# A change to a kernel

A Trainium2 kernel in raw Bass. Each change is traced through the code before it is run; then its result is given, and at the end why.

## The inputs

From the reference program:

~~~python
D_MODEL = 1024
BATCH = 1
SEQ = 256
DEPTH = 1
N_DIFF_HEADS = 8
DIFF_HEAD_DIM = 64
DIFF_V_DIM = 2 * DIFF_HEAD_DIM
DIFF_WIDTH = N_DIFF_HEADS * DIFF_V_DIM
POOL_WINDOWS = (2, 4, 8, 16)
N_POOL_GROUPS = len(POOL_WINDOWS)
POOL_GROUP_DIM = 128
POOL_WIDTH = N_POOL_GROUPS * POOL_GROUP_DIM
N_BRANCHES = 2
IN_COLS = 3 * DIFF_WIDTH + POOL_WIDTH + N_BRANCHES * D_MODEL
ROPE_THETA = 500000.0
ROT_DIM = DIFF_HEAD_DIM // 4
Q_BLOCK = 128
N_EXPERTS = 32
TOP_K = 4
D_FF_EXPERT = D_MODEL
SWIGLU_ALPHA = 1.702
SWIGLU_LIMIT = 7.0
NORM_EPS = 1e-6
SUBLN_EPS = 1e-5
N_MOD = 6
NEG_BIG = -1e30
kernel_name = "hybrid_diffattn_pool_moe_block"
_drawn_inputs = setup_inputs
def setup_inputs(seed: int = 0) -> dict:
    key = jax.random.key(seed)
    ks = jax.random.split(key, 26)
    L, D, E, F = DEPTH, D_MODEL, N_EXPERTS, D_FF_EXPERT
    def nrm(k, shape, s):
        return jax.random.normal(k, shape, jnp.float32) * s
    x = nrm(ks[0], (BATCH, SEQ, D), 1.0)
    c = nrm(ks[1], (BATCH, D), 1.0)
    positions = (jax.random.randint(ks[2], (BATCH, 1), 0, 1024) + jnp.arange(SEQ)[None, :]).astype(jnp.int32)
    return {
        "x": x,
        "c": c,
        "positions": positions,
        "w_ada": nrm(ks[3], (L, D, N_MOD * D), D ** -0.5),
        "b_ada": nrm(ks[4], (L, N_MOD * D), 0.01),
        "g_pre_mix": 1.0 + nrm(ks[5], (L, D), 0.05),
        "w_in": nrm(ks[6], (L, D, IN_COLS), D ** -0.5),
        "lambda_q1": nrm(ks[7], (L, DIFF_HEAD_DIM), 0.1),
        "lambda_k1": nrm(ks[8], (L, DIFF_HEAD_DIM), 0.1),
        "lambda_q2": nrm(ks[9], (L, DIFF_HEAD_DIM), 0.1),
        "lambda_k2": nrm(ks[10], (L, DIFF_HEAD_DIM), 0.1),
        "g_subln": 1.0 + nrm(ks[11], (L, DIFF_V_DIM), 0.05),
        "w_pool": nrm(ks[12], (L, N_POOL_GROUPS, POOL_GROUP_DIM, POOL_GROUP_DIM), POOL_GROUP_DIM ** -0.5),
        "pool_scale": 1.0 + nrm(ks[13], (L, POOL_WIDTH), 0.1),
        "w_proj_a": nrm(ks[14], (L, DIFF_WIDTH, D), DIFF_WIDTH ** -0.5),
        "w_proj_b": nrm(ks[15], (L, POOL_WIDTH, D), POOL_WIDTH ** -0.5),
        "w_out": nrm(ks[16], (L, D, D), D ** -0.5),
        "g_post_mix": 1.0 + nrm(ks[17], (L, D), 0.05),
        "g_pre_ffn": 1.0 + nrm(ks[18], (L, D), 0.05),
        "w_router": nrm(ks[19], (L, D, E), D ** -0.5),
        "b_router": nrm(ks[20], (L, E), 0.01),
        "w_exp1": nrm(ks[21], (L, E, D, 2 * F), D ** -0.5),
        "b_exp1": nrm(ks[22], (L, E, 2 * F), 0.01),
        "w_exp2": nrm(ks[23], (L, E, F, D), F ** -0.5),
        "b_exp2": nrm(ks[24], (L, E, D), 0.01),
        "g_post_ffn": 1.0 + nrm(ks[25], (L, D), 0.05),
    }
def setup_inputs(seed=0):
    import zlib
    import numpy as np
    out = dict(_drawn_inputs(seed))
    spreads = {}
    factors = {'lambda_k1': 64.832,
     'lambda_q2': 3.535,
     'lambda_k2': 12.501,
     'b_router': 3.191,
     'b_exp1': 8.0,
     'b_exp2': 8.0,
     'lambda_q1': 18.384}
    for name, (base, spread) in spreads.items():
        noise = np.random.default_rng([zlib.crc32(name.encode()), seed]).standard_normal(out[name].shape)
        drawn = base * np.exp(spread * noise) if base else spread * noise
        out[name] = __import__('jax').numpy.asarray(drawn.astype(out[name].dtype))
    for name, factor in factors.items():
        out[name] = (out[name] * factor).astype(out[name].dtype)
    return out
~~~

## The kernel

This version passes the check below. Parts that the changes do not touch are left out, as marked.

~~~python
from contextlib import ExitStack
import numpy as np
import concourse.bass as bass
from concourse import mybir
F32 = mybir.dt.float32
I32 = mybir.dt.int32
F32R = mybir.dt.float32r
BF16 = mybir.dt.bfloat16
ALU = mybir.AluOpType
ACT = mybir.ActivationFunctionType
AX = mybir.AxisListType
P = 128
D = 1024
T = 256
NT = T // P
KD = D // P
# ... lines 17 to 25 left out
E = 32
# ... lines 27 to 36 left out
IN_COLS = 3 * D + POOL_W + 2 * D
PI = float(np.float32(np.pi))
SLOTS = 128
MAX_ROUNDS = T // SLOTS
# ... lines 41 to 48 stand in the diff
C_TRI = C_MASK + 2 * P
# ... lines 50 to 66 left out
        for tt in range(NT):
            bands[:, tt, g] = band[tt * P:(tt + 1) * P]
    return bands
ADA_COLS = [0, 1, 2, 3]
# ... lines 71 to 73 left out
N_IN = IN_COLS // COLS
CHUNKS = ([("ada", b) for b in ADA_COLS] + [("in", b) for b in range(N_IN)]
# ... lines 76 to 81 stand in the diff
KH = KD // 2
HALF_CHUNK = KH * COLS
HI_RING, LO_RING = 4, 3
# ... lines 85 to 97 stand in the diff
R_GSUB = R_PS + NG
# ... lines 99 to 101 left out
def turn_parts():
    rest, parts = 2 * np.pi, []
    for bits in (10, 10, 24):
        scale = 2.0 ** (bits - 1 - np.floor(np.log2(rest)))
# ... lines 106 to 109 left out
def block_kernel(nc, A, out):
    w_ada, w_in = A["w_ada"][0], A["w_in"][0]
    w1, w2 = A["w_exp1"][0], A["w_exp2"][0]
    with ExitStack() as ctx:
        def sb(name, shape, dt=F32):
            return ctx.enter_context(nc.sbuf_tensor(name, shape, dt))
        def sem(name):
            return ctx.enter_context(nc.semaphore(name))
        ring = sb("ring", [P, NSLOT, SLOT])
        x = sb("x", [P, NT, D])
        consts = sb("consts", [P, C_COLS])
        gt = sb("gt", [P, 2, D])
        ones = sb("ones", [P, P])
# ... lines 123 to 133 stand in the diff
        ex = sb("ex", [P, NT, E])
        comb = sb("comb", [P, NT, E])
        combT = sb("combT", [E, T])
# ... lines 137 to 144 left out
        onehot = sb("onehot", [P, NT, SLOTS], BF16)
# ... lines 146 to 152 stand in the diff
            u = pre("u", [P, NT, POOL_W])
            gates = pre("gates", [P, NT, 2 * D])
            rows = pre("rows", [R_ALL, P])
            colsT = pre("colsT", [P, R_ALL])
# ... lines 157 to 166 left out
            gsub = pre("gsub", [P, 1])
# ... lines 168 to 176 left out
            ss_h = pre("ss_h", [P, NT, H])
            wr = pre("wr", [P, KD, E])
            br = pre("br", [P, E])
            top8 = pre("top8", [P, NT, 8])
# ... lines 181 to 186 stand in the diff
        xe_lo = sb("xe_lo", [P, KD, SLOTS], F32R)
# ... lines 188 to 194 left out
        ye_lo = sb("ye_lo", [P, D], F32R)
# ... lines 196 to 201 left out
        def bank(b):
            return ps[b - 4][:, :] if b >= 4 else ps_s[b // 2][:, b % 2, :]
# ... lines 204 to 207 left out
        mg = qk_flat[:, NT * D:2 * NT * D].rearrange("p (a b) -> p a b", a=NT)
        h2 = mg
# ... lines 210 to 229 stand in the diff
        x_loaded = sem("x_loaded")
# ... lines 231 to 240 left out
        trig_ready = sem("trig_ready")
# ... lines 242 to 248 stand in the diff
        qkT_ready = sem("qkT_ready")
        gpost_loaded = sem("gpost_loaded")
        b2_loaded = sem("b2_loaded")
# ... lines 252 to 263 left out
        pv_done = sem("pv_done")
# ... lines 265 to 276 stand in the diff
        mT_ready = sem("mT_ready")
# ... lines 278 to 300 left out
        zeroed = sem("zeroed")
# ... lines 302 to 304 left out
        lo_ready = sem("lo_ready")
# ... lines 306 to 317 left out
        sel_ready = sem("sel_ready")
# ... lines 319 to 331 left out
        def _(sp):
            def source(kind, b):
                if kind == "ada":
                    return w_ada[:, b * COLS:(b + 1) * COLS].rearrange("(k p) n -> p k n", p=P)
                if kind == "in":
                    return w_in[:, b * COLS:(b + 1) * COLS].rearrange("(k p) n -> p k n", p=P)
                if kind == "pa":
                    return A["w_proj_a"][0][:, b * COLS:(b + 1) * COLS].rearrange("(k p) n -> p k n", p=P)
                if kind == "pb":
                    return A["w_proj_b"][0].rearrange("(k p) n -> p k n", p=P)
# ... lines 342 to 355 stand in the diff
                    sp.wait_ge(out_done, NT + b + 1)
            def load_expert(e, j):
                if j < W1_CHUNKS:
                    src = w1[bass.ds(e, 1), :, j * COLS:(j + 1) * COLS]
                else:
                    src = w2[bass.ds(e, 1), :, (j - W1_CHUNKS) * COLS:(j - W1_CHUNKS + 1) * COLS]
                sp.dma_start(raw_chunk(j).rearrange("p (k n) -> p k n", n=COLS), src.rearrange("a (k p) n -> p (a k) n", p=P)).then_inc(chunk_loaded[j], 16)
# ... lines 363 to 370 left out
            ):
                sp.dma_start(dst, src).then_inc(rows_loaded, 16)
            def load(n):
                kind, b = CHUNKS[n]
# ... lines 375 to 382 stand in the diff
            for tt in range(NT):
                sp.dma_start(x[:, tt, :], A["x"][0, tt * P:(tt + 1) * P, :]).then_inc(x_loaded, 16)
            for n in range(1, 6):
                load(n)
            for part in range(PARTS):
                sp.dma_start(b1raw[part * E:(part + 1) * E, :], A["b_exp1"][0]).then_inc(b1_loaded, 16)
# ... lines 389 to 393 left out
            ):
                sp.dma_start(dst, src).then_inc(head_loaded, 16)
            for dst, src in (
# ... lines 397 to 400 left out
                (wpool, A["w_pool"][0].rearrange("g c d -> c g d")),
                (bands, A["pool_bands"]),
            ):
                sp.dma_start(dst, src).then_inc(vec_loaded, 16)
# ... lines 405 to 421 stand in the diff
                sp.dma_start(out[0, tt * P:(tt + 1) * P, :], y_sb[:, tt, :]).then_inc(stored, 16)
            sp.wait_ge(stored, 16 * NT)
# ... lines 424 to 432 stand in the diff
                        at = kk * T + tt * P
                        last = nc.tensor.transpose(bank(b)[:, at:at + P],
                                                   src[:, tt, (2 * group + kk) * P:(2 * group + kk + 1) * P], ident)
                last.then_inc(done, 1)
            def product(dst, lhs, rhs, k_tiles):
                for k in range(k_tiles):
                    last = nc.tensor.matmul(dst, lhs(k), rhs(k), start=(k == 0), stop=(k == k_tiles - 1))
# ... lines 440 to 445 stand in the diff
            for n in range(len(ADA_COLS)):
                wait_chunk(n)
                modulation(n, bank(n)).then_inc(mod_done, 1)
                if n == 1:
# ... lines 450 to 467 stand in the diff
                    pe.wait_ge(qkT_ready, j - 3)
                turn(qk, qk_turned, j, 4 + j % 4)
            pe.wait_ge(z_copied, Z_EARLY * NT)
# ... lines 471 to 483 left out
            def scores(i):
# ... lines 485 to 488 left out
                for c in range(2):
                    last = nc.tensor.matmul(ps_s[i % 2][:, c, 0:n], qkT[c * DH:(c + 1) * DH, h, tt * P:(tt + 1) * P],
# ... lines 491 to 508 stand in the diff
                    pe.wait_ge(attT_ready, i)
# ... lines 510 to 531 left out
            fill(UNITS - 1)
            pe.wait_ge(o_normed, NT)
            for j in range(4):
# ... lines 535 to 548 stand in the diff
                product(bank(4 + i), lambda g: yT[:, g, tt * P:(tt + 1) * P],
                        lambda g: chunk(n, NG)[:, g, half * COLS:(half + 1) * COLS], NG).then_inc(proj_b_done, 1)
            for j in range(4):
                pe.wait_ge(mg_ready, 2 * NT)
                turn(mg, m_turned, j, 4 + j)
            pe.wait_ge(mT_ready, 4)
            for i in range(2 * NT):
# ... lines 556 to 558 left out
                product(bank(i), lambda k: hT[:, k, tt * P:(tt + 1) * P], lambda k: chunk(m)[:, k, :],
                        KD).then_inc(out_done, 1)
# ... lines 561 to 563 left out
            pe.wait_ge(h2T_ready, KD)
# ... lines 565 to 597 left out
            def chunk_product(j, n, hi, lo, e):
                dst = bank(4 + j % 2)[:, :]
# ... lines 600 to 602 left out
                for half in range(2):
                    unit = 2 * j + half
                    pe.wait_ge(lo_ready, n * HALVES + (unit + 1))
# ... lines 606 to 608 left out
                    for kk in range(KH):
                        k = half * KH + kk
                        w_h = w_hi[:, unit % HI_RING, kk * COLS:(kk + 1) * COLS]
                        w_l = w_lo[:, unit % LO_RING, kk * COLS:(kk + 1) * COLS]
# ... lines 613 to 625 left out
            def scatter(last_one):
                for i in range(2 * NT):
                    tt, half = i // 2, i % 2
                    for part in (ye_hi, ye_lo):
                        last = nc.tensor.matmul(bank(i)[:, :], selT[:, tt * P:(tt + 1) * P],
                                                part[:, half * COLS:(half + 1) * COLS], start=False,
                                                stop=last_one and part is ye_lo, skip_group_check=True)
                last.then_inc(scattered, 1)
# ... lines 634 to 640 left out
            pe.wait_ge(b2_loaded, 16)
# ... lines 642 to 649 left out
            def item(n, ahead):
# ... lines 651 to 653 left out
                for j in range(W1_CHUNKS):
# ... lines 655 to 659 left out
                    if j == 1:
# ... lines 661 to 663 left out
                        for part in range(PARTS):
                            for tt in range(NT):
                                last = nc.tensor.matmul(bank(7)[:, T:T + 1], onehot[:, tt, :], cp[:, tt, part, bass.ds(e, 1)],
                                                        start=(part == 0 and tt == 0),
                                                        stop=(part == PARTS - 1 and tt == NT - 1))
                        last.then_inc(sel_turned, 1)
                    if j >= 1:
# ... lines 671 to 682 stand in the diff
                        pe.wait_ge(aT_hi_ready, n * 2 + 1)
# ... lines 684 to 691 left out
            pe.wait_ge(sel_ready, last_item + 2)
            scatter(True)
        @block.scalar
        def _(act):
            def copy(dst, src):
# ... lines 697 to 714 stand in the diff
            for r, gain in enumerate(("g_post_mix", "g_post_ffn")):
                act.dma_start(gpost[:, r, :], A[gain].broadcast_to((P, D))).then_inc(gpost_loaded, 16)
            for j in range(2):
                act.wait_ge(pool_done, j + 1)
                copy(dT[:, 2 * j:2 * j + 2, :], bank(j)[:, :]).then_inc(pool_copied, 1)
            act.wait_ge(lam_sums, 1)
            nc.scalar.activation(lam[:, 2:4], lam[:, 0:2], ACT.Exp).then_inc(lam_exp, 1)
            def exponents(i):
                n = (i % NT + 1) * P
                act.wait_ge(bias_ready, i + 1)
                for c in range(2):
                    last = nc.scalar.activation(sm[:, i % 2, c, 0:n], sm[:, i % 2, c, 0:n], ACT.Exp,
                                                bias=nbias[:, i % 2, c:c + 1], scale=SCALE,
                                                accum_out=rsum[:, i % 2, c:c + 1])
                    last.then_inc(exp_ready, 1)
            for i in range(UNITS + 2):
# ... lines 731 to 739 stand in the diff
                    act.wait_ge(att_turned, j + 1)
                    if j >= 2:
                        act.wait_ge(pv_done, j - 1)
                    copy(attT[:, j % 2, 0:n, :], bank(4)[:, 0:n * P]).then_inc(attT_ready, 1)
                if i >= 2:
                    j = i - 2
                    h, tt = j // NT, j % NT
                    act.wait_ge(pv_done, j + 1)
# ... lines 748 to 759 stand in the diff
            for i in range(2 * NT):
# ... lines 761 to 768 stand in the diff
                                     bias=negtop[:, tt:tt + 1]).then_inc(ex_ready, 1)
            def first_part(j):
                act.wait_ge(h2_back, j + 1)
                copy(hp[:, 0, :, 2 * j * P:(2 * j + 2) * P], bank(j)[:, :].rearrange("p (t c) -> p t c", t=NT)
# ... lines 773 to 782 left out
            copy(combT[:, :], bank(4)[0:E, 0:T]).then_inc(combT_ready, 1)
            def rounded_weights(unit, n):
                j, half = unit // 2, unit % 2
                if half == 0:
                    if j < CH:
                        act.wait_ge(chunk_loaded[j], n * 16 + 16)
                    else:
                        act.wait_ge(chunk_loaded[j - CH], n * 16 + 32)
                if unit >= HI_RING:
                    act.wait_ge(half_done, n * HALVES + (unit - HI_RING + 1))
                nc.scalar.activation(w_hi[:, unit % HI_RING, :],
                                     raw_chunk(j)[:, half * HALF_CHUNK:(half + 1) * HALF_CHUNK],
                                     ACT.Copy).then_inc(hi_ready, 1)
            def rounded_tokens(count, half):
                act.wait_ge(gathered, count)
                copy(xe_hi[:, half * KH:(half + 1) * KH, :], bank(6 + half)[:, :]).then_inc(xe_hi_ready, 1)
# ... lines 799 to 806 left out
            def item(n, ahead):
                def sigmoid(j):
                    act.wait_ge(gate_ready, n * W1_CHUNKS + (j + 1))
                    nc.scalar.activation(sg[:, :], zg[:, :], ACT.Sigmoid, scale=ALPHA).then_inc(sig_ready, 1)
# ... lines 811 to 814 left out
                for j in range(CH):
# ... lines 816 to 820 left out
                    if j == 1:
                        act.wait_ge(sel_turned, n + 1)
                        copy(wslot[:, :], bank(7)[:, T:T + 1])
                        copy(sel_next[:, :], bank(7)[:, 0:T]).then_inc(sel_copied, 1)
                        act.wait_ge(sel_copied, n + 1)
                    if j == 2:
                        act.wait_ge(a_turned, n * 2 + 1)
                        copy(aT_hi[:, 0:FB // 2, :], bank(6)[:, :]).then_inc(aT_hi_ready, 1)
                    if j == 3:
                        act.wait_ge(a_turned, n * 2 + 2)
                        copy(aT_hi[:, FB // 2:FB, :], bank(7)[:, :]).then_inc(aT_hi_ready, 1)
                        if ahead:
                            rounded_tokens(n * 2 + 3, 0)
                    if j == W1_CHUNKS:
                        act.wait_ge(scattered, n + 1)
                        copy(selT[:, :], sel_next[:, :]).then_inc(sel_ready, 1)
                    if j >= W1_CHUNKS:
                        half = j - W1_CHUNKS
                        act.wait_ge(half_done, n * HALVES + (2 * j + 2))
                        nc.scalar.activation(ye_hi[:, half * COLS:(half + 1) * COLS], bank(4 + half)[:, :], ACT.Copy,
                                             scale=wslot[:, 0:1]).then_inc(ye_hi_ready, 1)
# ... lines 842 to 853 left out
        def _(dve):
# ... lines 855 to 888 left out
            def modulation(at, cols, bias, gain):
                step(nc.vector.tensor_tensor(mod[:, at:at + 2, :], cols, colsT[:, bias:bias + 2 * KD], ALU.add))
                step(nc.vector.scalar_tensor_tensor(mod[:, at + 1, :], mod[:, at + 1, :], 1.0,
                                                    colsT[:, gain:gain + KD], ALU.add, ALU.mult))
# ... lines 893 to 903 left out
            for n in range(len(ADA_COLS)):
                dve.wait_ge(mod_done, n + 1)
# ... lines 906 to 911 stand in the diff
            freq = consts[:, C_FREQ:C_FREQ + HALF]
# ... lines 913 to 923 left out
            step(nc.vector.tensor_tensor(a1, a1, a2, ALU.add))
# ... lines 925 to 930 stand in the diff
                t1, t2 = t[:, :, 0:HALF], t[:, :, HALF:ROT]
# ... lines 932 to 935 left out
                step(nc.vector.tensor_tensor(rope_tmp[:, 3], t1, sin, ALU.mult))
# ... lines 937 to 942 stand in the diff
                    last = nc.vector.tensor_scalar(yT[:, g, :], bank(2 + j)[:, (g % 2) * T:(g % 2 + 1) * T],
# ... lines 944 to 964 left out
            def combine(i):
# ... lines 966 to 971 left out
                nc.vector.scalar_tensor_tensor(sm[:, b, 0, 0:n], sm[:, b, 0, 0:n], rinv[:, b, 0:1],
# ... lines 973 to 979 stand in the diff
                    row_to_columns(src, mod2[:, 4 * j:4 * j + 4]).then_inc(fill_dve, 1)
                    dve.wait_ge(fill_dve, i + 1 - FILL_ACT)
# ... lines 982 to 989 left out
            for i in range(UNITS + 1):
                if i < UNITS:
# ... lines 992 to 997 stand in the diff
            inverse_rms(ss_h[:, :, :].rearrange("p t h -> p (t h)"), DV, SUB_EPS)
# ... lines 999 to 1001 left out
                                        ).then_inc(o_normed, 1)
# ... lines 1003 to 1012 stand in the diff
                half, tt = i // NT, i % NT
                dve.wait_ge(proj_b_done, i + 1)
                step(nc.vector.tensor_tensor(junk[:, 0:COLS], bank(4 + i)[:, :],
                                             gates[:, tt, D + half * COLS:D + (half + 1) * COLS], ALU.mult))
                part = mg[:, tt, half * COLS:(half + 1) * COLS]
                nc.vector.tensor_tensor(part, part, junk[:, 0:COLS], ALU.add).then_inc(mg_ready, 1)
                dve.wait_ge(mg_ready, i + 1)
# ... lines 1020 to 1085 left out
            def first_rest(j):
                cols = slice(2 * j * P, (2 * j + 2) * P)
                dve.wait_ge(h2_part1, j + 1)
                nc.vector.tensor_tensor(h2_rests[:, j % 2, :].rearrange("p (t c) -> p t c", t=NT),
                                        bank(j)[:, :].rearrange("p (t c) -> p t c", t=NT), hp[:, 0, :, cols],
                                        ALU.subtract).then_inc(h2_rest, 1)
            def third_part(j):
# ... lines 1093 to 1095 left out
                nc.vector.tensor_tensor(hp[:, 2, :, cols], h2_rests[:, j % 2, :].rearrange("p (t c) -> p t c", t=NT),
                                        hp[:, 1, :, cols], ALU.subtract).then_inc(h2_ready, 1)
# ... lines 1098 to 1111 left out
            nc.vector.memset(st[:, 13:14], 0.0).then_inc(sel_ready, 1)
            dve.wait_ge(ye_lo_ready, 2)
            dve.wait_ge(sel_ready, 1)
            last_item = dve.value_load(last_i[0:1, 0:1], min_val=E - 1, max_val=ITEMS - 2)
            def rest_weights(unit, n):
                j, half = unit // 2, unit % 2
                if unit >= LO_RING:
                    dve.wait_ge(half_done, n * HALVES + (unit - LO_RING + 1))
                dve.wait_ge(hi_ready, n * HALVES + (unit + 1))
                nc.vector.tensor_tensor(w_lo[:, unit % LO_RING, :],
                                        raw_chunk(j)[:, half * HALF_CHUNK:(half + 1) * HALF_CHUNK],
                                        w_hi[:, unit % HI_RING, :].bitcast(F32), ALU.subtract).then_inc(lo_ready, 1)
# ... lines 1124 to 1132 left out
            def item(n, ahead):
# ... lines 1134 to 1136 left out
                def clamp(j):
                    dve.wait_ge(half_done, n * HALVES + (2 * j + 2))
# ... lines 1139 to 1141 left out
                    nc.vector.tensor_scalar(zg[:, :], z[:, 0:COLS:2], LIMIT, None, ALU.min).then_inc(gate_ready, 1)
# ... lines 1143 to 1152 left out
                def rest_activations(half):
                    dve.wait_ge(aT_hi_ready, n * 2 + (half + 1))
                    blocks = slice(half * FB // 2, (half + 1) * FB // 2)
                    nc.vector.tensor_tensor(aT_lo[:, blocks, :], bank(6 + half)[:, :], aT_hi[:, blocks, :].bitcast(F32),
                                            ALU.subtract).then_inc(aT_lo_ready, 1)
                def rest_results(half):
                    dve.wait_ge(ye_hi_ready, n * 2 + (half + 1))
                    own = slice(half * COLS, (half + 1) * COLS)
                    nc.vector.scalar_tensor_tensor(ye_lo[:, own], bank(4 + half)[:, :], wslot[:, 0:1],
                                                   ye_hi[:, own].bitcast(F32), ALU.mult, ALU.subtract
                                                   ).then_inc(ye_lo_ready, 1)
# ... lines 1164 to 1166 left out
                for j in range(CH):
# ... lines 1168 to 1185 left out
                    elif j == W1_CHUNKS:
# ... lines 1187 to 1195 stand in the diff
            with dve.Fori(0, last_item) as n:
# ... lines 1197 to 1206 left out
        def _(pool):
# ... lines 1208 to 1212 left out
            pool.wait_ge(b1_loaded, 16 * PARTS)
            step(nc.gpsimd.tensor_copy(b1p[:, :], b1raw))
            for part in range(1, PARTS):
                own = slice(part * E, (part + 1) * E)
                for _ in range(part):
                    step(nc.gpsimd.tensor_tensor(b1raw[own, :], b1raw[own, :], b1p[own, :], ALU.subtract))
                    step(nc.gpsimd.tensor_copy(b1p[own, :], b1raw[own, :]))
            nc.gpsimd.memset(pool_mark[:, :], 0.0).then_inc(b1_ready, 1)
            pool.wait_ge(rows_loaded, 16 * 7)
# ... lines 1222 to 1227 stand in the diff
            nc.gpsimd.memset(ye_hi[:, :].bitcast(F32), 0.0).then_inc(zeroed, 1)
# ... lines 1229 to 1248 left out
~~~

## The check

Each version is built for the chip and then run in the instruction-level simulator with its race detector on. The run must end, and the outputs must be finite and agree with the reference within bounds. A version can fail by a data race, a semaphore race, a deadlock, NaN or inf, wrong values, a read of memory that it has not written, or a refusal by the build. The simulator fills memory that was never written with NaN and refuses most reads of bytes that still belong to an earlier tile.

## Change 1, to the kernel above

~~~diff
--- before.py
+++ after.py
@@ -41,8 +41,7 @@
 assert MAX_ROUNDS == 2
 ITEMS = E + TOPK * T // SLOTS + 1
 COLS = 512
-NSLOT = 4
-RAW_SLOTS = 3
+NSLOT = 3
 SLOT = KD * COLS
 C_IDENT = 0
 C_MASK = C_IDENT + P
@@ -76,6 +75,11 @@
           + [("ada", b) for b in ADA_GATE1 + ADA_COLS2 + ADA_GATE2]
           + [("pa", 0), ("pa", 1), ("pb", 0), ("out", 0), ("out", 1)])
 NPRE = len(CHUNKS)
+FIRST_SLOT = -NPRE % NSLOT
+SPLIT = [n for n, (kind, _) in enumerate(CHUNKS) if kind in ("in", "pa")]
+QUARTERS = 4
+QUARTER = SLOT // QUARTERS
+Q_RING = 3
 W1_CHUNKS = 4
 W2_CHUNKS = 2
 CH = W1_CHUNKS + W2_CHUNKS
@@ -85,13 +89,15 @@
 HALVES = 2 * CH
 PARTS = 3
 Z_EARLY = 7
-FILLS = ([(("in", b), tt) for b in range(Z_EARLY, N_IN) for tt in range(NT)]
+FILLS = ([(("in", b), half) for b in range(Z_EARLY, N_IN) for half in range(2)]
          + [(("ada", b), None) for b in ADA_GATE1 + ADA_COLS2 + ADA_GATE2])
 FILL_CHUNKS = {c for c, _ in FILLS}
 FILL_LAST = {c: f for f, (c, _) in enumerate(FILLS)}
 FILL_ACT = NT * (N_IN - Z_EARLY)
 UNITS = H * NT
-assert len(FILLS) == UNITS
+PA_QUARTER = QUARTERS * N_IN
+ALL_QUARTERS = PA_QUARTER + 2 * QUARTERS
+assert len(FILLS) == UNITS and NT == 2
 R_BADA, R_C = 0, 48
 R_GPM, R_GPF = R_C + KD, R_C + 2 * KD
 R_PS = R_C + 3 * KD
@@ -123,11 +129,10 @@
         st = sb("st", [P, 16])
         root = sb("root", [P, 3, NT * H])
         b1p = sb("b1p", [PARTS * E, 2 * FF], BF16)
-        pick = sb("pick", [PARTS * E, E, P], BF16)
         pick1 = sb("pick1", [PARTS * E, E])
         ident_b = sb("ident_b", [P, P], BF16)
-        hp = sb("hp", [P, PARTS, NT, D], BF16)
         cp = sb("cp", [P, NT, PARTS, E], BF16)
+        b2 = sb("b2", [E, D])
         posm = sb("posm", [P, NT, E])
         logit = sb("logit", [P, NT, E + 8])
         mask = sb("mask", [P, NT, E])
@@ -146,7 +151,11 @@
         def pre(name, shape, dt=F32):
             return before.enter_context(nc.sbuf_tensor(name, shape, dt))
         with ExitStack() as before:
+            p_lo_ring = pre("p_lo", [P, Q_RING, QUARTER], F32R)
+            p_hi_ring = pre("p_hi", [P, Q_RING, QUARTER], F32R)
             hT = pre("hT", [P, KD, T])
+            hT_hi = pre("hT_hi", [P, KD, T], F32R)
+            hT_lo = pre("hT_lo", [P, KD, T], F32R)
             qk = pre("qk", [P, NT, 2 * D])
             qkT = pre("qkT", [P, 2 * H, T])
             v = pre("v", [P, NT, D])
@@ -181,6 +190,8 @@
             repl = pre("repl", [P, NT, E + 8])
             negtop = pre("negtop", [P, NT])
             wsum = pre("wsum", [P, NT])
+        hp = sb("hp", [P, PARTS, NT, D], BF16)
+        pick = sb("pick", [PARTS * E, E, P], BF16)
         w_hi = sb("w_hi", [P, HI_RING, HALF_CHUNK], F32R)
         w_lo = sb("w_lo", [P, LO_RING, HALF_CHUNK], F32R)
         xe_hi = sb("xe_hi", [P, KD, SLOTS], F32R)
@@ -210,20 +221,20 @@
         gpost = mg
         qkT_flat = qkT[:, :, :].rearrange("p a b -> p (a b)")
         squares = qkT_flat[:, 0:2 * NT * COLS].rearrange("p (a b) -> p a b", a=2 * NT)
-        oT = qkT[:, 0:KD, :]
+        oT_hi, oT_lo = hT_hi, hT_lo
+        p_hi, p_lo = ([ring_[:, i, :] for i in range(Q_RING)] for ring_ in (p_hi_ring, p_lo_ring))
         g_flat = gates[:, :, :].rearrange("p a b -> p (a b)")
         dT = g_flat[:, 0:NG * T].rearrange("p (g t) -> p g t", g=NG)
         b1raw = v[:, :, :].rearrange("p a b -> p (a b)")[0:PARTS * E, :]
         wpool = g_flat[:, 1536:2048].rearrange("p (g d) -> p g d", g=NG)
         bands = g_flat[:, 2048:4096].rearrange("p (a g t) -> p a g t", a=NT, g=NG)
         yT = u[:, :, :].rearrange("p a b -> p (a b)").rearrange("p (g t) -> p g t", g=NG)
-        b2 = g_flat[0:E, 3072:4096]
         h2_rests = junk[:, :].rearrange("p (a b) -> p a b", a=2)
         y_sb = ring[:, 0, 0:NT * D].rearrange("p (a b) -> p a b", a=NT)
         y_junk = ring[:, 1, 0:D]
         ident = consts[:, C_IDENT:C_IDENT + P]
         def raw_chunk(j):
-            return ring[:, j % RAW_SLOTS, :]
+            return ring[:, j % NSLOT, :]
         chunk_loaded = [sem(f"chunk{j}_loaded") for j in range(CH)]
         slot_loaded = [sem(f"slot{s}_loaded") for s in range(NSLOT)]
         rows_loaded = sem("rows_loaded")
@@ -242,7 +253,13 @@
         xn_ready = sem("xn_ready")
         x_turned = sem("x_turned")
         hT_ready = sem("hT_ready")
-        z_done = sem("z_done")
+        hT_hi_ready = sem("hT_hi_ready")
+        hT_lo_ready = sem("hT_lo_ready")
+        quarter_rounded = sem("quarter_rounded")
+        quarter_split = sem("quarter_split")
+        quarter_done = sem("quarter_done")
+        oT_hi_ready = sem("oT_hi_ready")
+        oT_lo_ready = sem("oT_lo_ready")
         z_copied = sem("z_copied")
         roped = sem("roped")
         qk_turned = sem("qk_turned")
@@ -265,12 +282,10 @@
         o_copied = sem("o_copied")
         o_normed = sem("o_normed")
         o_turned = sem("o_turned")
-        oT_ready = sem("oT_ready")
         fill_done = sem("fill_done")
         fill_act = sem("fill_act")
         fill_dve = sem("fill_dve")
         gates_ready = sem("gates_ready")
-        proj_a_done = sem("proj_a_done")
         proj_b_done = sem("proj_b_done")
         mg_ready = sem("mg_ready")
         m_turned = sem("m_turned")
@@ -342,14 +357,12 @@
                 return A["w_out"][0][:, b * COLS:(b + 1) * COLS].rearrange("(k p) n -> p k n", p=P)
             def wait_used(n):
                 kind, b = CHUNKS[n]
-                if kind == "ada" and b in ADA_COLS:
+                if n in SPLIT:
+                    sp.wait_ge(quarter_split, QUARTERS * (SPLIT.index(n) + 1))
+                elif kind == "ada" and b in ADA_COLS:
                     sp.wait_ge(mod_done, b + 1)
-                elif kind == "in" and b < Z_EARLY:
-                    sp.wait_ge(z_done, NT * (b + 1))
-                elif (kind, b) in FILL_CHUNKS:
-                    sp.wait_ge(fill_done, FILL_LAST[(kind, b)] + 1)
-                elif kind == "pa":
-                    sp.wait_ge(proj_a_done, NT * (b + 1))
+                elif kind == "ada":
+                    sp.wait_ge(fill_done, FILL_LAST[(kind, b)] + 1 - FILL_ACT)
                 elif kind == "pb":
                     sp.wait_ge(proj_b_done, 2 * NT)
                 else:
@@ -375,8 +388,8 @@
                 if n >= NSLOT:
                     wait_used(n - NSLOT)
                 shape = KD if kind != "pb" else NG
-                dst = ring[:, n % NSLOT, :].rearrange("p (k n) -> p k n", k=shape)
-                sp.dma_start(dst, source(kind, b)).then_inc(slot_loaded[n % NSLOT], 16)
+                dst = ring[:, (n + FIRST_SLOT) % NSLOT, :].rearrange("p (k n) -> p k n", k=shape)
+                sp.dma_start(dst, source(kind, b)).then_inc(slot_loaded[(n + FIRST_SLOT) % NSLOT], 16)
             load(0)
             sp.dma_start(pos_i[:, :], A["positions"].rearrange("a (t p) -> (a p) t", p=P),
                          allow_slow_non_contiguous=True).then_inc(pos_loaded, 16)
@@ -405,17 +418,17 @@
             for n in range(6, NPRE):
                 load(n)
             for j in range(CH):
-                if j < RAW_SLOTS:
+                if j < NSLOT:
                     wait_used(NPRE - NSLOT + j)
                 else:
-                    sp.wait_ge(lo_ready, 2 * (j - RAW_SLOTS + 1))
+                    sp.wait_ge(lo_ready, 2 * (j - NSLOT + 1))
                 load_expert(0, j)
             sp.wait_ge(items_ready, 1)
             last_item = sp.value_load(last_i[0:1, 0:1], min_val=E - 1, max_val=ITEMS - 2)
             with sp.Fori(0, last_item) as n:
                 e = sp.value_load(item_e_i[0:1, bass.ds(n + 1, 1)], min_val=0, max_val=E - 1)
                 for j in range(CH):
-                    sp.wait_ge(lo_ready, n * HALVES + 2 * (CH + j - RAW_SLOTS + 1))
+                    sp.wait_ge(lo_ready, n * HALVES + 2 * (CH + j - NSLOT + 1))
                     load_expert(e, j)
             for tt in range(NT):
                 sp.wait_ge(y_ready, tt + 1)
@@ -424,9 +437,9 @@
         @block.tensor
         def _(pe):
             def chunk(n, k=KD):
-                return ring[:, n % NSLOT, :].rearrange("p (k n) -> p k n", k=k)
+                return ring[:, (n + FIRST_SLOT) % NSLOT, :].rearrange("p (k n) -> p k n", k=k)
             def wait_chunk(n):
-                pe.wait_ge(slot_loaded[n % NSLOT], 16 * (n // NSLOT + 1))
+                pe.wait_ge(slot_loaded[(n + FIRST_SLOT) % NSLOT], 16 * sum((m - n) % NSLOT == 0 for m in range(n + 1)))
             def turn(src, done, group, b):
                 for kk in range(2):
                     for tt in range(NT):
@@ -440,6 +453,18 @@
                 return last
             def modulation(n, dst):
                 return product(dst, lambda k: silu_rep[:, k, :], lambda k: chunk(n)[:, k, :], KD)
+            def split_quarter(q, hi, lo, dst):
+                quarter = q % QUARTERS
+                pe.wait_ge(quarter_split, q + 1)
+                for tt in range(NT):
+                    rows_of = slice(tt * P, (tt + 1) * P)
+                    for kk in range(2):
+                        k = 2 * quarter + kk
+                        w_h, w_l = (part[q % Q_RING][:, kk * COLS:(kk + 1) * COLS] for part in (p_hi, p_lo))
+                        nc.tensor.matmul(dst(tt), hi[:, k, rows_of], w_h, start=(k == 0), stop=False)
+                        nc.tensor.matmul(dst(tt), hi[:, k, rows_of], w_l, start=False, stop=False)
+                        last = nc.tensor.matmul(dst(tt), lo[:, k, rows_of], w_h, start=False, stop=(k == KD - 1))
+                last.then_inc(quarter_done, 1)
             pe.wait_ge(rows_loaded, 16 * 7)
             nc.tensor.transpose(bank(0)[:, 0:R_ALL], rows[:, :], ident[0:R_ALL, 0:R_ALL]).then_inc(rows_turned, 1)
             pe.wait_ge(silu_ready, 1)
@@ -450,18 +475,13 @@
                     for j in range(4):
                         pe.wait_ge(xn_ready, NT)
                         turn(xn, x_turned, j, 4 + j)
-            for i in range(Z_EARLY * NT):
-                b, tt = i // NT, i % NT
-                n = len(ADA_COLS) + b
-                wait_chunk(n)
-                if i >= 4:
-                    pe.wait_ge(z_copied, i - 3)
-                for k in range(KD):
-                    if i == 0:
-                        pe.wait_ge(hT_ready, k + 1)
-                    last = nc.tensor.matmul(bank(i % 4), hT[:, k, tt * P:(tt + 1) * P], chunk(n)[:, k, :],
-                                            start=(k == 0), stop=(k == KD - 1))
-                last.then_inc(z_done, 1)
+            for c in range(Z_EARLY):
+                for quarter in range(QUARTERS):
+                    if c == 0:
+                        pe.wait_ge(hT_lo_ready, quarter + 1)
+                    if c >= 2 and quarter == 0:
+                        pe.wait_ge(z_copied, NT * (c - 1))
+                    split_quarter(QUARTERS * c + quarter, hT_hi, hT_lo, lambda tt: bank(2 * (c % 2) + tt))
             for j in range(8):
                 pe.wait_ge(roped, NT)
                 if j >= 4:
@@ -491,18 +511,20 @@
                                             qkT[c * DH:(c + 1) * DH, H + h, 0:n], start=True, stop=True)
                 last.then_inc(scores_done, 1)
             def fill(f):
-                (c, tt), dst = FILLS[f], bank(6 + f % 2)
+                c, half = FILLS[f]
+                if half is not None:
+                    if f % 2 == 0 and f >= 2:
+                        pe.wait_ge(fill_act, f)
+                    for quarter in range(2 * half, 2 * half + 2):
+                        split_quarter(QUARTERS * (Z_EARLY + f // 2) + quarter, hT_hi, hT_lo, lambda tt: bank(6 + tt))
+                    return
                 n = CHUNKS.index(c)
                 wait_chunk(n)
-                if 2 <= f < FILL_ACT + 2:
-                    pe.wait_ge(fill_act, f - 1)
-                elif f >= FILL_ACT + 2:
+                if f < FILL_ACT + 2:
+                    pe.wait_ge(fill_act, FILL_ACT)
+                else:
                     pe.wait_ge(fill_dve, f - 1 - FILL_ACT)
-                if c[0] == "in":
-                    last = product(dst, lambda k: hT[:, k, tt * P:(tt + 1) * P], lambda k: chunk(n)[:, k, :], KD)
-                else:
-                    last = modulation(n, dst)
-                last.then_inc(fill_done, 1)
+                modulation(n, bank(6 + f % 2)).then_inc(fill_done, 1)
             def turn_probs(i):
                 pe.wait_ge(att_ready, i + 1)
                 if i >= 1:
@@ -535,14 +557,14 @@
                 if j == 3:
                     pe.wait_ge(fill_dve, UNITS - FILL_ACT)
                 turn(o, o_turned, j, 4 + j)
+            for half in range(2):
+                for quarter in range(QUARTERS):
+                    if half == 0:
+                        pe.wait_ge(oT_lo_ready, quarter + 1)
+                    elif quarter == 0:
+                        pe.wait_ge(oT_lo_ready, QUARTERS)
+                    split_quarter(PA_QUARTER + QUARTERS * half + quarter, oT_hi, oT_lo, lambda tt: bank(2 * half + tt))
             n = CHUNKS.index(("pb", 0))
-            pe.wait_ge(oT_ready, 4)
-            for i in range(2 * NT):
-                half, tt = i // NT, i % NT
-                m = CHUNKS.index(("pa", half))
-                wait_chunk(m)
-                product(bank(i), lambda k: oT[:, k, tt * P:(tt + 1) * P], lambda k: chunk(m)[:, k, :],
-                        KD).then_inc(proj_a_done, 1)
             wait_chunk(n)
             for i in range(2 * NT):
                 half, tt = i // NT, i % NT
@@ -671,12 +693,12 @@
                         if j == 3:
                             pe.wait_ge(sel_copied, n + 1)
                         turn_activations(j - 1, n)
+                pe.wait_ge(sel_ready, n + 1)
+                scatter(False)
                 if ahead:
                     pe.wait_ge(aT_hi_ready, n * 2 + 1)
                     pe.wait_ge(aT_lo_ready, n * 2 + 1)
                     gather(n + 2, 0)
-                pe.wait_ge(sel_ready, n + 1)
-                scatter(False)
                 for j in range(W1_CHUNKS, CH):
                     pe.wait_ge(l1_used, n * W1_CHUNKS + (j - 1))
                     if j == W1_CHUNKS:
@@ -697,18 +719,34 @@
                 return nc.scalar.activation(dst, src, ACT.Copy)
             act.wait_ge(cols_ready, 1)
             nc.scalar.activation(sig_c[:, :], colsT[:, R_C:R_C + KD], ACT.Sigmoid).then_inc(csig_ready, 1)
+            def rounded_quarter(q):
+                n = SPLIT[q // QUARTERS]
+                if q % QUARTERS == 0:
+                    act.wait_ge(slot_loaded[(n + FIRST_SLOT) % NSLOT],
+                                16 * sum((m - n) % NSLOT == 0 for m in range(n + 1)))
+                if q >= Q_RING:
+                    act.wait_ge(quarter_done, q - Q_RING + 1)
+                own = slice(q % QUARTERS * QUARTER, (q % QUARTERS + 1) * QUARTER)
+                copy(p_hi[q % Q_RING], ring[:, (n + FIRST_SLOT) % NSLOT, own]).then_inc(quarter_rounded, 1)
+            for j in range(4):
+                act.wait_ge(hT_ready, 2 * j + 2)
+                copy(hT_hi[:, 2 * j:2 * j + 2, :], hT[:, 2 * j:2 * j + 2, :]).then_inc(hT_hi_ready, 1)
+                if j < Q_RING:
+                    rounded_quarter(j)
             act.wait_ge(ang_ready, 1)
             nc.scalar.activation(cs[:, :, :, :], ang[:, 0:2, :, :], ACT.Sin).then_inc(trig_ready, 1)
-            for i in range(Z_EARLY * NT):
-                b, tt = i // NT, i % NT
-                act.wait_ge(z_done, i + 1)
-                if i == 4 * NT:
+            for b in range(Z_EARLY):
+                for q in range(QUARTERS * b + Q_RING, QUARTERS * (b + 1) + Q_RING):
+                    rounded_quarter(q)
+                act.wait_ge(quarter_done, QUARTERS * (b + 1))
+                if b == 4:
                     act.wait_ge(b1_ready, 1)
-                if i == 0:
+                if b == 0:
                     act.wait_ge(x_turned, 4)
-                dst = (qk[:, tt, b * COLS:(b + 1) * COLS] if b < 4 else
-                       v[:, tt, (b - 4) * COLS:(b - 3) * COLS] if b < 6 else u[:, tt, :])
-                copy(dst, bank(i % 4)[:, :]).then_inc(z_copied, 1)
+                for tt in range(NT):
+                    dst = (qk[:, tt, b * COLS:(b + 1) * COLS] if b < 4 else
+                           v[:, tt, (b - 4) * COLS:(b - 3) * COLS] if b < 6 else u[:, tt, :])
+                    copy(dst, bank(2 * (b % 2) + tt)).then_inc(z_copied, 1)
             for j in range(8):
                 act.wait_ge(qk_turned, j + 1)
                 copy(qkT[:, 2 * j:2 * j + 2, :], bank(4 + j % 4)[:, :]).then_inc(qkT_ready, 1)
@@ -731,9 +769,14 @@
                 if i < UNITS:
                     exponents(i)
                 if i < FILL_ACT:
-                    b, tt = FILLS[i][0][1] - Z_EARLY, FILLS[i][1]
-                    act.wait_ge(fill_done, i + 1)
-                    copy(gates[:, tt, b * COLS:(b + 1) * COLS], bank(6 + i % 2)[:, :]).then_inc(fill_act, 1)
+                    first = QUARTERS * Z_EARLY + 2 * i + Q_RING
+                    for q in range(first, min(first + 2, PA_QUARTER)):
+                        rounded_quarter(q)
+                    if i % 2:
+                        b = i // 2
+                        act.wait_ge(quarter_done, QUARTERS * (Z_EARLY + b + 1))
+                        for tt in range(NT):
+                            copy(gates[:, tt, b * COLS:(b + 1) * COLS], bank(6 + tt)).then_inc(fill_act, 1)
                 if 1 <= i <= UNITS:
                     j = i - 1
                     n = j % NT + 1
@@ -748,12 +791,17 @@
                     nc.scalar.activation(o_sq[:, j % 2, :], bank(5)[:, 0:DV], ACT.Square,
                                          accum_out=ss_h[:, tt, h:h + 1])
                     copy(o[:, tt, h * DV:(h + 1) * DV], bank(5)[:, 0:DV]).then_inc(o_copied, 1)
-            for tt in range(NT):
-                nc.scalar.activation(gates[:, tt, :], gates[:, tt, :], ACT.Sigmoid).then_inc(gates_ready, 1)
+            for q in range(PA_QUARTER, PA_QUARTER + Q_RING):
+                rounded_quarter(q)
             for j in range(4):
                 act.wait_ge(o_turned, j + 1)
-                nc.scalar.activation(oT[:, 2 * j:2 * j + 2, :], bank(4 + j)[:, :], ACT.Copy,
-                                     scale=gsub[:, 0:1]).then_inc(oT_ready, 1)
+                nc.scalar.activation(oT_hi[:, 2 * j:2 * j + 2, :], bank(4 + j)[:, :], ACT.Copy,
+                                     scale=gsub[:, 0:1]).then_inc(oT_hi_ready, 1)
+            rounded_quarter(PA_QUARTER + Q_RING)
+            for tt in range(NT):
+                nc.scalar.activation(gates[:, tt, :], gates[:, tt, :], ACT.Sigmoid).then_inc(gates_ready, 1)
+            for q in range(PA_QUARTER + Q_RING + 1, ALL_QUARTERS):
+                rounded_quarter(q)
             for j in range(4):
                 act.wait_ge(m_turned, j + 1)
                 copy(hT[:, 2 * j:2 * j + 2, :], bank(4 + j)[:, :]).then_inc(mT_ready, 1)
@@ -761,8 +809,7 @@
                 act.wait_ge(out_done, i + 1)
                 nc.scalar.activation(squares[:, i, :], bank(i)[:, :], ACT.Square,
                                      accum_out=out_ss[:, i:i + 1]).then_inc(out_squared, 1)
-            act.wait_ge(mg_ready, 2 * NT)
-            act.dma_start(b2, A["b_exp2"][0]).then_inc(b2_loaded, 16)
+            act.dma_start(b2[:, :], A["b_exp2"][0]).then_inc(b2_loaded, 16)
             act.wait_ge(mask_ready, 1)
             for tt in range(NT):
                 nc.scalar.activation(ex[:, tt, :], logit[:, tt, 0:E], ACT.Exp,
@@ -906,6 +953,20 @@
                 step(row_to_columns(bank(n), mod2[:, 4 * n:4 * n + 4]))
             modulation(0, mod2[:, :], R_BADA, R_GPM)
             modulate(x_turned, 0, hT_ready)
+            def split_rest(q):
+                n = SPLIT[q // QUARTERS]
+                if q >= Q_RING:
+                    dve.wait_ge(quarter_done, q - Q_RING + 1)
+                dve.wait_ge(quarter_rounded, q + 1)
+                own = slice(q % QUARTERS * QUARTER, (q % QUARTERS + 1) * QUARTER)
+                nc.vector.tensor_tensor(p_lo[q % Q_RING], ring[:, (n + FIRST_SLOT) % NSLOT, own],
+                                        p_hi[q % Q_RING].bitcast(F32), ALU.subtract).then_inc(quarter_split, 1)
+            for j in range(4):
+                dve.wait_ge(hT_hi_ready, j + 1)
+                nc.vector.tensor_tensor(hT_lo[:, 2 * j:2 * j + 2, :], hT[:, 2 * j:2 * j + 2, :],
+                                        hT_hi[:, 2 * j:2 * j + 2, :].bitcast(F32), ALU.subtract).then_inc(hT_lo_ready, 1)
+                if j < Q_RING:
+                    split_rest(j)
             dve.wait_ge(pos_loaded, 16)
             step(nc.vector.tensor_copy(pos_f[:, :], pos_i[:, :]))
             a0, a1, a2 = ang[:, 0, :, :], ang[:, 1, :, :], ang[:, 2, :, :]
@@ -925,6 +986,8 @@
             nc.vector.tensor_scalar(a1, a1, PI, -PI, ALU.min, ALU.max).then_inc(ang_ready, 1)
             dve.wait_ge(trig_ready, 1)
             rope_tmp = junk[:, :].rearrange("p (a h d) -> p a h d", a=4, d=HALF)
+            for q in range(Q_RING, 4 * QUARTERS + Q_RING):
+                split_rest(q)
             for tt in range(NT):
                 dve.wait_ge(z_copied, 3 * NT + tt + 1)
                 t = qk[:, tt, :].rearrange("p (h d) -> p h d", d=DH)
@@ -937,6 +1000,9 @@
                 nc.vector.tensor_tensor(t1, rope_tmp[:, 0], rope_tmp[:, 1], ALU.subtract)
                 nc.vector.tensor_tensor(t2, rope_tmp[:, 2], rope_tmp[:, 3], ALU.add).then_inc(roped, 1)
                 dve.wait_ge(roped, tt + 1)
+                split_rest(4 * QUARTERS + Q_RING + tt)
+            for q in range(4 * QUARTERS + Q_RING + NT, QUARTERS * Z_EARLY + Q_RING):
+                split_rest(q)
             for j in range(2):
                 dve.wait_ge(pool_done, 3 + j)
                 for g in range(2 * j, 2 * j + 2):
@@ -973,7 +1039,7 @@
                                                sm[:, b, 1, 0:n], ALU.mult, ALU.add).then_inc(att_ready, 1)
             def use_fill(i):
                 (_, b), _ = FILLS[i]
-                dve.wait_ge(fill_done, i + 1)
+                dve.wait_ge(fill_done, i + 1 - FILL_ACT)
                 src = bank(6 + i % 2)
                 if b in ADA_COLS2:
                     j = b - ADA_COLS2[0]
@@ -992,6 +1058,10 @@
                     mask_scores(i)
                 if i >= 1:
                     combine(i - 1)
+                if i < FILL_ACT:
+                    first = QUARTERS * Z_EARLY + 2 * i + Q_RING
+                    for q in range(first, min(first + 2, PA_QUARTER)):
+                        split_rest(q)
                 if FILL_ACT <= i < UNITS - 1:
                     use_fill(i)
             dve.wait_ge(o_copied, UNITS)
@@ -1003,10 +1073,23 @@
             use_fill(UNITS - 1)
             dve.wait_ge(fill_dve, UNITS - FILL_ACT)
             modulation(2, mod2[:, :], R_BADA + 3 * KD, R_GPF)
+            for j in range(4):
+                dve.wait_ge(oT_hi_ready, j + 1)
+                nc.vector.scalar_tensor_tensor(oT_lo[:, 2 * j:2 * j + 2, :], bank(4 + j)[:, :], gsub[:, 0:1],
+                                               oT_hi[:, 2 * j:2 * j + 2, :].bitcast(F32), ALU.mult, ALU.subtract
+                                               ).then_inc(oT_lo_ready, 1)
+                if j < Q_RING:
+                    split_rest(PA_QUARTER + j)
+            split_rest(PA_QUARTER + Q_RING)
             dve.wait_ge(gates_ready, NT)
             for i in range(2 * NT):
                 half, tt = i // NT, i % NT
-                dve.wait_ge(proj_a_done, i + 1)
+                if tt == 0:
+                    first = PA_QUARTER + QUARTERS * (half + 1)
+                    if half == 0:
+                        for q in range(first, ALL_QUARTERS):
+                            split_rest(q)
+                    dve.wait_ge(quarter_done, first)
                 step(nc.vector.tensor_tensor(mg[:, tt, half * COLS:(half + 1) * COLS], bank(i)[:, :],
                                              gates[:, tt, half * COLS:(half + 1) * COLS], ALU.mult))
             for i in range(2 * NT):
@@ -1187,9 +1270,9 @@
                         weights(2 * j + 4)
                         if ahead:
                             rest_tokens(n * 2 + 4, 1)
+                        rest_results(0)
                         weights(2 * j + 5)
                     else:
-                        rest_results(0)
                         weights(2 * j + 4)
                         rest_results(1)
                         weights(2 * j + 5)
@@ -1222,6 +1305,7 @@
             step(nc.gpsimd.tensor_copy(ident_b[:, :], ident))
             step(nc.gpsimd.tensor_tensor(pick1[:, :], ident[0:PARTS * E, 0:E], ident[0:PARTS * E, E:2 * E], ALU.add))
             step(nc.gpsimd.tensor_tensor(pick1[:, :], pick1[:, :], ident[0:PARTS * E, 2 * E:3 * E], ALU.add))
+            pool.wait_ge(quarter_done, ALL_QUARTERS)
             step(nc.gpsimd.tensor_copy(pick[:, :, :], pick1[:, :].unsqueeze(2).broadcast_to((PARTS * E, E, P))))
             nc.gpsimd.memset(pool_mark[:, :], 1.0).then_inc(tables_ready, 1)
             pool.wait_ge(comb_ready, 1)
~~~

### Trace

1. Hunks in order:
   - Constants: `NSLOT` 4 to 3, `FIRST_SLOT`, `SPLIT`, quarter constants, `FILLS` by half.
   - SBUF: `b2` gets its own tensor; `p_hi`/`p_lo` rings, `hT_hi` and `hT_lo` are added before the scope ends; `hp` and `pick` move after it.
   - Aliases: `oT_hi, oT_lo = hT_hi, hT_lo`. Semaphores `quarter_rounded/split/done`, `hT_hi/lo_ready`, `oT_hi/lo_ready` are new; `z_done`, `oT_ready`, `proj_a_done` go.
   - SP: `wait_used`, slot index, expert preload waits.
   - PE: `split_quarter` for z (banks 0-3), gate fills (6, 7) and projection a (0-3); scatter moves before gather.
   - ACT: `rounded_quarter`, copies regrouped, `b2` DMA unguarded.
   - DVE: `split_rest`, `use_fill` count, `oT_lo`, earlier `rest_results(0)`.
   - Pool: waits `quarter_done` before `pick`.

2. Constants. `IN_COLS` = 5632, `N_IN` = 11. `UNITS` = 16; fills are 8 halves plus 8 ada. `NPRE` = 4+11+8+5 = 28, `FIRST_SLOT` = 2. `SPLIT` is chunks 4..14, 23, 24. `PA_QUARTER` = 44, `ALL_QUARTERS` = 52. Expert chunk 0 takes slot 0; chunk 25 sits in (25+2)%3 = 0, and its `wait_used(25)` is `proj_b_done` 4. These agree.

3. Does a slot get overwritten early? `load(7)` waits `quarter_split` 4, all of chunk 4. Each split follows `dve.wait_ge(quarter_rounded, q + 1)`, so both readers are finished. `load(26)` waits 48, `load(27)` waits 52. Ada chunk 15 is f=8: `fill_done` 1, the first such increment now. DVE `use_fill(8)` also waits 1. The `slot_loaded` target counts the chunks up to n in that slot, and the next load there comes only after that chunk is consumed. No second increment can meet the wait.

4. Does the smaller ring stall SP early? `load(3)`, `load(4)`, `load(5)` wait `mod_done` 1, 2, 3. Count 3 needs `xn_ready`; x and rows are issued earlier. The head loads now follow it; DVE's early lines are left out, so whether they wait for `head_loaded` is not visible.

5. Quarter ring, first trips. ACT rounds q=0..2 unguarded, DVE splits them, PE waits `hT_lo_ready` and `quarter_split`. q=3 waits `quarter_done` 1. ACT b=0 rounds 3..6 (6 waits done 4), then copies banks 0, 1. PE c=2 waits `z_copied` 2. Overwriting `p_hi[q%3]` requires done q-2, which follows both the DVE split and the PE read.

6. Middle trip. DVE splits up to 18, then rope waits `z_copied` 7 and 8. ACT b=3 rounds to 18 and waits done 16, both supplied. DVE splits 19 and 20 around rope and 21..30 after it; ACT b=6 ends at 30. PE c=6 needs only q=27. No cycle. ACT still waits `b1_ready` before v is written.

7. Fills. PE fill(i) uses quarters 28+2i and 29+2i; ACT and DVE at trip i handle 31+2i and 32+2i, needing fill(i). Trip 6 handles 43 only, trip 7 none. Could DVE waiting on fill(i) before `combine(i)` block PE? The old `use_fill(i)` for i=8..14 stands in that same position, so PE already issues fill(i) ahead of `turn_probs(i)` there. fill(i) needs split 29+2i, from trip i-1, hence scores(i-1). The PE unit loop is left out, so this last order is not closed by a printed line; fill(7) does need it.

8. Banks 6, 7. f=0 now writes both. f=2 waits `fill_act` 2, which ACT gives at i=1 after done 32. f=8, 9 wait 8; f=10 waits `fill_dve` 1. The groups interleave across two different banks, with `start` only at k=0, so the `has_written` rule on the Trainium skill's PSUM page is kept: no second clearing matmul hits an open group's bank.

9. Projection a. ACT rounds 44..46, where q=46 waits done 44, so `hT_hi` is free before `oT_hi` is written. DVE writes `oT_lo` after `oT_hi_ready`, reading bank 4+j after ACT has left it. The operation has one PSUM input, and the output is SBUF. Split 47 waits done 45, which PE reaches from `oT_lo` 1 and split 45. Then gates are ready, 48..51 are split, DVE waits 48 and later 52. PE's half 1 waits `oT_lo_ready` 4, which also frees banks 4-7 for projection b.

10. Precision. Each product is hi·hi, hi·lo, lo·hi, the remainder being a subtraction from `bitcast(F32)` of the rounded part. Only lo·lo is dropped. That is the expert path's scheme. K tiles 2·quarter+kk run over 0..7.

11. New aliases. Bytes from the scope base: `p_lo` 0..12288, `p_hi` ..24576, `hT` ..32768, `hT_hi` ..40960, `hT_lo` ..49152, `qk` ..65536, `qkT` ..81920, `v` ..90112. `hp` is 12288, exactly over `p_lo`; `pick` 12288..20480 is over `p_hi`; `w_hi` ..53248; `w_lo` ..77824. `pick` is guarded by `pool.wait_ge(quarter_done, ALL_QUARTERS)`. `hp` is first written after `h2_back`, far beyond quarter 51. `w_lo` lies over `mg`/`h2` and `squares`: DVE writes it after `hi_ready`, behind ACT's squares and `h2_back` waits. `ye_hi` is cleared after `comb_ready`.

12. Does the Pool wait block a consumer of `tables_ready`? Its waits are left out. `pick` serves the expert biases, after projection a, so a cycle would need an early waiter. `b2` is now unshared, so its DMA needs no `mg_ready`; PE waits `b2_loaded`.

13. Space. Persistent: ring -16384, `pick` -8192, `hp` -12288, `b2` +4096 = -32768. Early scope: +24576+16384 = +40960. Early peak grows 8192 bytes; the late one shrinks 12288. The total cannot be formed.

14. Expert loop. Scatter waits `sel_ready` n+1, given by the previous item (or the memset), so ACT's later `gathered` wait closes. ACT's `scattered` wait comes after it. `rest_results(0)` waits `ye_hi_ready`, which needs units 8, 9 on PE; their `w_lo` was written earlier. ACT's further rounding needs at most units 10, 11 and 12, whose rests precede unit 13. Unit 13 is not needed for it, so the move makes no cycle. Raw slots were already three, so `lo_ready` counts are unchanged.

15. Weighing. No printed line fails. The riskiest new access is `pick` over the live `p_hi` ring, closed by Pool's wait for `quarter_done` 52. Left over are the 8 KiB of early growth, the unseen PE unit order and unseen early waits on `tables_ready` or `head_loaded`. The forecast is a pass, with a build refusal for space or a deadlock as the alternatives.

Verdict before the run: it passes the check (chance of passing: 79 in 100).

### Result

The version passed the check.

## Why change 1 passed

A near version failed with a data race:

~~~text
RaceCondition: Single-core race (core 0)
WRITE(ye_lo) without proper synchronization with prior op WRITE(gates) that updates b2_loaded to 16, but this WRITE only waited on b2_loaded >= 0. The prior op is SDMA packets on HWDGE queue of Activation (qActDynamicHW) engines 0,1,2,3,4,5,6,7,8,9,10,11,12,13,14,15 (#2 on engine 0).
Prior Instruction I-2529 : ACT DMACopy wait:S[mg_ready]>=4 out=[dt.float32@gates_set+3072:[[4096, 32], [1, 1024]]] in=[dt.float32@in_b_exp2_dram_set:[[1024, 32], [1, 1024]]] queue=qActDynamicHW mode=Copy oob_is_err=True cce_op=AluOpType.bypass single_packet=False ant_dge_precooked=True  update:S[b2_loaded]+=16
[cut]
~~~

From that version to this one:

~~~diff
--- before.py
+++ after.py
@@ -133,4 +133,5 @@
         ident_b = sb("ident_b", [P, P], BF16)
         cp = sb("cp", [P, NT, PARTS, E], BF16)
+        b2 = sb("b2", [E, D])
         posm = sb("posm", [P, NT, E])
         logit = sb("logit", [P, NT, E + 8])
@@ -229,5 +230,4 @@
         bands = g_flat[:, 2048:4096].rearrange("p (a g t) -> p a g t", a=NT, g=NG)
         yT = u[:, :, :].rearrange("p a b -> p (a b)").rearrange("p (g t) -> p g t", g=NG)
-        b2 = g_flat[0:E, 3072:4096]
         h2_rests = junk[:, :].rearrange("p (a b) -> p a b", a=2)
         y_sb = ring[:, 0, 0:NT * D].rearrange("p (a b) -> p a b", a=NT)
@@ -810,6 +810,5 @@
                 nc.scalar.activation(squares[:, i, :], bank(i)[:, :], ACT.Square,
                                      accum_out=out_ss[:, i:i + 1]).then_inc(out_squared, 1)
-            act.wait_ge(mg_ready, 2 * NT)
-            act.dma_start(b2, A["b_exp2"][0]).then_inc(b2_loaded, 16)
+            act.dma_start(b2[:, :], A["b_exp2"][0]).then_inc(b2_loaded, 16)
             act.wait_ge(mask_ready, 1)
             for tt in range(NT):
~~~

The riskiest place is the overlay of late tensors on early ones. The two part rings and `hT_hi`/`hT_lo` push `gates` up by 40960 bytes, counted from the base of the scope. `hp` and `pick` moving after the scope push the late tensors up by 20480 from the same base. Which late tensor lands on which part of `gates` therefore changes.

The near version kept `b2 = g_flat[0:E, 3072:4096]`. Its message names both ends: the Activation-queue DMA into `gates_set+3072`, and a WRITE of `ye_lo` that "only waited on b2_loaded >= 0". The DMA waited for `mg_ready` 4, which orders its start after earlier work. Nothing made the `ye_lo` writer wait for its completion. The Trainium skill's DMA page gives the rule: data has landed only at the full completion count.

`b2 = sb("b2", [E, D])` removes the shared bytes. The tensor lies outside the scope, so no late tensor overlays it. Dropping `act.wait_ge(mg_ready, 2 * NT)` is then safe, since the DMA no longer overwrites a part of `gates`, and PE still waits `pe.wait_ge(b2_loaded, 16)`.

In the earlier passing kernel `b2` also lay in `gates`. The different layout likely put it under a tensor written later; those declarations are left out.

On a chip. No chip run of this version is shown, and a pass in the simulator leaves that open.

The trace in hindsight. The forecast was right. Step 12 comes nearest with "`b2` is now unshared", but uses it only to excuse the missing `mg_ready` wait. Step 11 lays out the late tensors only up to `w_lo` at 77824, so it stops before `gates`, which starts at 94208 from the scope base, and never places `ye_lo`. Steps 4, 7 and 12 rested on left-out lines; the result settles those doubts (head loads, the PE unit order, early waits on `tables_ready`), and the 8192 bytes of early growth in step 13 fit.

To carry over. When a change adds to or shifts a scope whose bytes later tensors reuse, place each late tensor over the early ones again, and check that its first writer waits for the completion of any DMA still writing there.
